# A change to a kernel

A Trainium2 kernel in Tile. Each change is traced through the code before it is run; then its result is given, and at the end why.

## The inputs

From the reference program:

~~~python
D_MODEL = 1024
BATCH = 1
SEQ = 128
DEPTH = 2
DEC_BATCH = 1
DEC_SEQ = 512
PAST_LEN = 128
GRID_W = 64
HEAD_DIM = 64
HQ_ATTN = D_MODEL // (2 * HEAD_DIM)
KV_ATTN = HQ_ATTN // 4
HQ_SWA = D_MODEL // (2 * HEAD_DIM)
KV_SWA = HQ_SWA // 4
WINDOW = 128
Q_BLOCK = 128
ROPE_THETA = 10000.0
RET_DK = 256
RET_DV = 512
RET_HEADS = D_MODEL // RET_DK
RET_CHUNK = 128
D_FF = 4 * D_MODEL
EPS = 1e-6
NEG_INF = -1e30
ADA_CHUNKS = 6
ATTN_Q_W = HQ_ATTN * HEAD_DIM
ATTN_KV_W = KV_ATTN * HEAD_DIM
SWA_Q_W = HQ_SWA * HEAD_DIM
SWA_KV_W = KV_SWA * HEAD_DIM
ATTN_SPLITS = [ATTN_Q_W, ATTN_Q_W + ATTN_KV_W, ATTN_Q_W + 2 * ATTN_KV_W,
               ATTN_Q_W + 2 * ATTN_KV_W + SWA_Q_W, ATTN_Q_W + 2 * ATTN_KV_W + SWA_Q_W + SWA_KV_W]
ATTN_IN_W = ATTN_Q_W + 2 * ATTN_KV_W + SWA_Q_W + 2 * SWA_KV_W
ATTN_OUT_W = ATTN_Q_W + SWA_Q_W
RET_QK_W = RET_HEADS * RET_DK
RET_V_W = RET_HEADS * RET_DV
RET_SPLITS = [RET_QK_W, 2 * RET_QK_W, 2 * RET_QK_W + RET_V_W]
~~~

The reference program's inputs, by name, type and shape:

~~~text
x_prompt: float32 [1, 128, 1024]
x_sample: float32 [1, 512, 1024]
c: float32 [1, 1024]
cache_l0_attn_k: float32 [1, 128, 2, 64]
cache_l0_attn_v: float32 [1, 128, 2, 64]
cache_l0_swa_k: float32 [1, 128, 2, 64]
cache_l0_swa_v: float32 [1, 128, 2, 64]
state_l1_ret_fwd: float32 [1, 4, 256, 512]
state_l1_ret_bwd: float32 [1, 4, 256, 512]
c_ctx: float32 [1024]
l0_ada_w: float32 [1024, 6144]
l0_ada_b: float32 [6144]
l0_norm_mix: float32 [1024]
l0_norm_mlp: float32 [1024]
l0_w_in: float32 [1024, 1536]
l0_q_norm: float32 [64]
l0_k_norm: float32 [64]
l0_sink: float32 [8]
l0_w_out: float32 [1024, 1024]
l0_mlp_w1: float32 [1024, 4096]
l0_mlp_w2: float32 [4096, 1024]
l1_ada_w: float32 [1024, 6144]
l1_ada_b: float32 [6144]
l1_norm_mix: float32 [1024]
l1_norm_mlp: float32 [1024]
l1_w_in: float32 [1024, 6144]
l1_ret_decay_fwd: float32 [4]
l1_ret_decay_bwd: float32 [4]
l1_ret_gn: float32 [4, 512]
l1_w_out: float32 [2048, 1024]
l1_mlp_w1: float32 [1024, 4096]
l1_mlp_w2: float32 [4096, 1024]
final_norm: float32 [1024]
~~~

## The kernel

This version passes the check below. Parts that the changes do not touch are left out, as marked.

~~~python
from contextlib import ExitStack
import concourse.bass as bass
import concourse.tile as tile
from concourse import mybir
F32 = mybir.dt.float32
F32R = mybir.dt.float32r
ACTF = mybir.ActivationFunctionType
ALU = mybir.AluOpType
AX = mybir.AxisListType
P = 128
NT = 640
HALF = 320
KT = 8
SUB = 1024
# ... lines 15 to 19 left out
    at, n = {}, 0
    for name, w in widths:
        at[name] = (n, n + w)
        n += w
    return at, n
VC, NVEC = columns(("cond", 16), ("nmix0", 16), ("nmlp0", 16), ("nmix1", 16), ("nmlp1", 16), ("nfin", 8),
                   ("adab", 192), ("gn", 16), ("qg", 1), ("kg", 1), ("sink", 8), ("dec", 8), ("pos", 2))
CC, NCON = columns(("ident", 128), ("blk", 128), ("perm", 128), ("cos", 512), ("sin", 512))
MC, NMASK = columns(("prev", 128), ("next", 128))
RC, NRC = columns(("row", 896), ("cosr", 8), ("sinr", 8), ("cosc", 64), ("sinc", 64))
def plan():
# ... lines 31 to 38 stand in the diff
        for u in range(4):
            ada(0, j, u)
    out += [("wout0", r, n) for r in range(2) for n in range(4)]
    def mlp(l):
        m = [("w1", l, n) for n in range(8)]
        for c in range(4):
            if c < 3:
                m.append(("w1", l, 8 * (c + 1)))
                m += [("w2", l, c, n) for n in range(8)]
                m += [("w1", l, 8 * (c + 1) + n) for n in range(1, 8)]
            else:
                m += [("w2o", l, r, n) for r in (6, 7) for n in range(4)]
        return m
    late = [(0, 5, u) for u in range(4)] + [(1, j, u) for j in (1, 0, 2, 4, 3, 5) for u in range(4)]
    m = mlp(0)
    for i in range(0, len(m), 2):
        out += m[i:i + 2]
        if i >= 2 and late:
            ada(*late.pop(0))
    assert not late
    q = [[("wq", h, 0), ("wq", h, 1), ("wk", h, 0), ("wk", h, 1)] for h in range(4)]
    for h in range(4):
# ... lines 61 to 63 left out
        if h < 3:
            out.append(q[h + 1][0])
        out += [("wout1", h, n) for n in range(4)]
    out += mlp(1)
    assert len(out) % 2 == 0
    for i, s in enumerate(out):
        if s[0] == "ada":
            assert i % 2 == s[4]
    return out
PLAN = plan()
# ... lines 74 to 79 left out
class Prog:
    def __init__(self, ctx, tc, ins, outs):
        self.tc, self.nc, self.ins, self.outs = tc, tc.nc, ins, outs
        pool = lambda name, bufs, **k: ctx.enter_context(tc.tile_pool(name=name, bufs=bufs, **k))
        self.const = pool("const", 1)
        self.wraw = pool("wraw", RAWS)
        self.wsp = pool("wsp", SLOTS)
        self.tmp = pool("tmp", 4)
        self.nrm = pool("nrm", 1)
        self.small = pool("small", 4)
        self.raws = {}
        self.dma_at = 16
        self.pos = 16
        self.live = []
        self.first = 0
        self.taken = 0
        self.held = 0
        self.later = []
    def fill(self):
        while self.dma_at < len(PLAN) and self.dma_at < (self.pos // 2 + RAWS) * 2:
            t = self.wraw.tile([P, 2 * SUB], F32, tag="wr", name="wr")
            i = self.dma_at
            self.nc.sync.dma_start(
                out=t.rearrange("p (s n) -> p s n", s=2),
                in_=self.ins["w"][i:i + 2].rearrange("s p n -> p s n"),
            )
            self.raws[i // 2] = t
            self.dma_at += 2
    def pump(self, n=1, ada_pe=False):
        nc = self.nc
        while n > 0 and self.pos < len(PLAN):
            i = self.pos
            what = PLAN[i]
            raw = self.raws[i // 2]
# ... lines 114 to 121 stand in the diff
                r = raw[:, (i % 2) * SUB:(i % 2 + 1) * SUB]
                hi = self.wsp.tile([P, SUB], F32R, tag="wh", name="wh")
                lo = self.wsp.tile([P, SUB], F32R, tag="wl", name="wl")
                nc.scalar.copy(hi, r)
                nc.vector.tensor_tensor(lo, r, hi.bitcast(F32), ALU.subtract)
                self.live.append((what, hi, lo))
                self.held += 1
# ... lines 129 to 134 stand in the diff
            self.pump()
        got, hi, lo = self.live.pop(0)
        assert got == what, (got, what)
# ... lines 138 to 145 stand in the diff
        def turn():
            for i in range(2):
                nc.tensor.transpose(ps[:, 256 + 2 * i:258 + 2 * i], acc[:2, 128 * i:128 * i + 128],
                                    self.ident[:2, :2])
            n = 8 * j + 2 * u
            b = VC["adab"][0] + 2 * (48 * l + n)
            nc.vector.tensor_tensor(
# ... lines 153 to 186 stand in the diff
                nc.tensor.matmul(
                    ps[0:2, 0:256], self.pick[:, 2 * c:2 * c + 2], acc[:, 256 * c:256 * c + 256],
# ... lines 189 to 195 stand in the diff
        return self.ps["pp"].tile([P, 1024], F32, tag="pp", name="pp")
    def modc(self, l, j):
        return self.mod[:, l, 16 * j:16 * j + 16]
    def gain(self, l, j, name):
        a = self.gains[l, j]
        self.nc.vector.scalar_tensor_tensor(a, self.modc(l, j), 1.0, self.vcol(name), ALU.add, ALU.mult)
        return a
    def vcol(self, name):
        return self.vec[:, VC[name][0]:VC[name][1]]
    def acc_new(self):
        return self.nrm.tile([P, HALF], F32, tag="acc", name="acc")
    def sq_acc(self, acc, kt, half):
        nc = self.nc
        x = self.xT[:, kt, HALF * half:HALF * half + HALF]
        if kt == 0:
            nc.scalar.activation(acc, x, ACTF.Square)
# ... lines 212 to 218 stand in the diff
        nc.scalar.activation(out, v, ACTF.Abs_reciprocal_sqrt)
# ... lines 220 to 259 stand in the diff
        for i in n:
            mm(out[i], wh, rh[i], start=start, stop=False)
        for i in n:
            mm(out[i], wh, rl[i], start=False, stop=False)
        for i in n:
            mm(out[i], wl, rh[i], start=False, stop=stop)
    def gemm(self, outs, halves, hi, lo, col, act, kts, ko, start=True, stop=True):
        for j, kt in enumerate(kts):
            c = col(j)
            sl = [slice(HALF * h, HALF * h + HALF) for h in halves]
            self.mm(
                outs, hi[:, c:c + P], lo[:, c:c + P], [act[:, kt, s] for s in sl], [act[:, ko + kt, s] for s in sl],
                start and j == 0, stop and j == len(kts) - 1,
            )
    def gemm_in(self, ps, hi, lo, ha, halves=(0, 1)):
        outs = [ps[:, 512 * h:512 * h + HALF] for h in halves]
        self.gemm(outs, halves, hi, lo, lambda j: P * j, ha, range(KT), KT)
    def both(self, ps):
        return ps.rearrange("p (b n) -> p b n", b=2)[:, :, :HALF]
    def two(self, t):
        return t.rearrange("p (b n) -> p b n", b=2)
    def residual(self, kt, half, ps, g):
        o = HALF * half
        for s, e, c in self.pieces(half):
            k = 2 * kt + c
            x = self.xT[:, kt, s:e]
            self.nc.vector.scalar_tensor_tensor(x, ps[:, s - o:e - o], g[:, k:k + 1], x, ALU.mult, ALU.add)
    def residual_both(self, kt, ps, g):
        for h in range(2):
# ... lines 289 to 295 stand in the diff
                    ws.append(self.take(*name))
                hi, lo = ws[i]
                ps = self.pp()
                for m in range(2):
# ... lines 300 to 321 stand in the diff
            epilogue(i, ps[i])
    def scope(self, name, side="right", bufs=1):
        s = ExitStack()
        p = s.enter_context(self.tc.tile_pool(name=name, bufs=bufs, side=side))
        return p, s.close
    def psums(self, name, **tags):
        s = ExitStack()
        return {t: s.enter_context(self.tc.tile_pool(name=name + t, bufs=b, space=bass.MemoryType.PSUM))
# ... lines 330 to 340 stand in the diff
        self.vec = c.tile([P, NVEC], F32, name="vec")
        nc.sync.dma_start(out=self.vec, in_=ins["vec"])
        self.ident = c.tile([P, P], F32, name="ident")
        nc.sync.dma_start(out=self.ident, in_=ins["con"][:, 0:P])
        self.xT = c.tile([P, KT, NT], F32, name="xT")
        self.ones = c.tile([P, P], F32, name="ones")
        nc.vector.memset(self.ones, 1.0 / 1024)
        self.eps = c.tile([P, 1], F32, name="eps")
        nc.vector.memset(self.eps, EPS)
        self.pick = c.tile([P, 4], F32, name="pick")
        nc.vector.memset(self.pick, 0.0)
        nc.vector.memset(self.pick[:, 0:1], 1.0)
        nc.vector.memset(self.pick[:, 3:4], 1.0)
        self.mod = c.tile([P, 2, 96], F32, name="mod")
        self.gains = {(l, j): c.tile([P, 16], F32, name=f"a{l}{j}") for l in range(2) for j in (1, 4)}
# ... lines 356 to 383 stand in the diff
        nc.gpsimd.dma_start(out=self.con, in_=ins["con"][:, P:NCON])
        self.kh = [kv.tile([P, 768], F32R, name=f"kh{i}") for i in range(4)]
# ... lines 386 to 402 stand in the diff
        close_att()
        self.close_ps()
        self.ps, self.close_ps = self.psums("pp1", pp=4)
        hp, self.close_ha = self.scope("ha1", side="left")
        self.ha = hp.tile([P, 16, NT], F32R, name="ha")
        a2, b2 = self.gain(0, 4, "nmlp0"), self.modc(0, 3)
        second = self.last_piece(
            [("wout0", 1, n) for n in range(4)], OView(self.g, 8), range(4), 4, self.modc(0, 2),
            lambda r, half: self.modulate(self.ha, a2, b2, r, half),
        )
        close_kv()
        return second
# ... lines 415 to 417 left out
    def put_k(self, r, g, cols):
        nc = self.nc
        for i in range(2):
            own, other = slice(64 * i, 64 * i + 64), slice(64 - 64 * i, 128 - 64 * i)
            kh, kl = self.kh[2 * g + i], self.kl[2 * g + i]
            nc.scalar.copy(kh[own, cols], r[own])
            nc.scalar.copy(kh[other, cols], r[own])
            nc.vector.tensor_tensor(kl[own, cols], r[own], kh[own, cols].bitcast(F32), ALU.subtract)
            nc.vector.tensor_copy(kl[other, cols], kl[own, cols].bitcast(F32))
    def ctx_kv(self):
        nc = self.nc
        for g in range(2):
            k = self.tmp.tile([P, NT], F32, tag="t", name="kc")
            nc.gpsimd.dma_start(out=k[:, :128], in_=self.ins["kctx"][g])
            nc.gpsimd.dma_start(out=k[:, 128:256], in_=self.ins["vctx"][g])
            self.put_k(k[:, :128], g, slice(640, 768))
            vc = self.two(k[:, 128:256])
            vh = self.v[:, 5, 2 * g:2 * g + 2, 0:64]
            nc.scalar.copy(vh, vc)
            nc.vector.tensor_tensor(self.v[:, 5, 2 * g:2 * g + 2, 64:128], vc, vh.bitcast(F32), ALU.subtract)
    def head_norm(self, ps, gain):
        nc = self.nc
        r = self.tmp.tile([P, NT], F32, tag="t", name="r")
        y = self.tmp.tile([P, NT], F32, tag="t", name="y")
        nc.scalar.activation(self.two(r), self.both(ps), ACTF.Square)
        ms = self.pp()
        for h in range(2):
            nc.tensor.matmul(ms[:, 512 * h:512 * h + HALF], self.cons("blk"), r[:, HALF * h:HALF * h + HALF],
                             start=True, stop=True)
        self.rsqrt(self.two(y), self.both(ms), self.two(r))
        nc.vector.scalar_tensor_tensor(self.two(r), self.both(ps), gain, self.two(y), ALU.mult, ALU.mult)
        return r, y
    def rope(self, r, t):
        nc = self.nc
        sw = self.pp()
        x = r[:, 128:NT]
        nc.tensor.matmul(sw[:, :512], self.cons("perm"), x, start=True, stop=True)
        nc.vector.tensor_tensor(x, x, self.cons("cos"), ALU.mult)
        nc.vector.tensor_tensor(t[:, :512], sw[:, :512], self.cons("sin"), ALU.mult)
        nc.vector.tensor_tensor(x, x, t[:, :512], ALU.add)
    def in_proj0(self, ha):
        nc = self.nc
        pend = None
        for n in (4, 5, 10, 11, 0, 1, 2, 3, 6, 7, 8, 9):
            hi, lo = self.take("win0", n)
            ps = self.pp()
            self.gemm_in(ps, hi, lo, ha)
            if pend is not None:
                self.in_epilogue0(*pend)
            self.done()
            pend = (n, ps)
        self.in_epilogue0(*pend)
    def in_epilogue0(self, n, ps):
        nc = self.nc
        g = int(n >= 6)
        if n in (5, 11):
            r = self.tmp.tile([P, NT], F32, tag="t", name="r")
            nc.scalar.copy(self.two(r), self.both(ps))
            nc.gpsimd.dma_start(out=self.outs["v0"][g], in_=r[:, :128])
            vt = self.pp()
# ... lines 478 to 480 left out
            for i in range(2):
                vh = self.v[:, 0:5, 2 * g + i, 0:64]
                src = s[:, :, 64 * i:64 * i + 64]
                nc.scalar.copy(vh, src)
                nc.vector.tensor_tensor(self.v[:, 0:5, 2 * g + i, 64:128], src, vh.bitcast(F32), ALU.subtract)
            return
        if g == 0:
            r, t = self.head_norm(ps, self.vcol("qg" if n < 4 else "kg"))
        else:
            r = self.tmp.tile([P, NT], F32, tag="t", name="r")
            t = self.tmp.tile([P, NT], F32, tag="t", name="t")
# ... lines 492 to 513 left out
    def spans(self, h, t):
        if h < 8:
            return [(128, 512, 0), (640, 128, 512)]
        b0, b1 = max(t - 1, 0), min(t + 1, 3)
# ... lines 518 to 521 left out
    def qk(self, h, t):
# ... lines 523 to 526 left out
        for k0, n, c in self.spans(h, t):
            ad = []
            if h >= 8 and k0 < 640:
# ... lines 530 to 532 left out
                if t < 3:
                    ad.append((128 * (t + 1 - b0), 128))
            self.scores(s[:, c:c + n], h, q, slice(k0, k0 + n), stop=not ad)
# ... lines 536 to 540 left out
    def t_step(self, h, b, ts, ps):
        pt = self.ps["t"].tile([P, 512], F32, tag="t", name="pt")
        for j, t in enumerate(ts):
            if h < 8:
                c = 128 * b
            else:
                b0, b1 = max(t - 1, 0), min(t + 1, 3)
                c = 128 * (b1 - b0 + 1) if b == 4 else 128 * (b - b0)
            self.nc.tensor.transpose(pt[:, 128 * j:128 * j + 128], ps[t][:, c:c + 128], self.ident)
        return pt[:, :128 * len(ts)]
    def pv_step(self, pv, h, i, b, ts, hi, lo):
        nc = self.nc
        c = slice(128 * ts[0], 128 * ts[-1] + 128)
# ... lines 554 to 556 left out
    def o_step(self, pv, h, o):
        nc = self.nc
        u = self.tmp.tile([P, NT], F32, tag="t", name="u")
        nc.scalar.copy(u[0:64, :512], pv[64:128])
        p0 = 64 * (h % 2)
        nc.vector.tensor_tensor(o[p0:p0 + 64], pv[0:64], u[0:64, :512], ALU.add)
# ... lines 563 to 568 left out
    def timeline(self, fill):
        nc = self.nc
        n = 16
        ps = {h: [] for h in range(n)}
        neg, den, es, turned, pvs = {}, {}, {}, {}, {}
# ... lines 574 to 578 left out
        for tau in range(-6, 5 * n + 2):
            self.tau = tau
            now, before, first = tile_at(tau), tile_at(tau - 1), tile_at(tau - 2)
# ... lines 582 to 589 left out
            if before:
                h, t = before
                p = self.attp.tile([P, NT], F32, tag="p", name="p", bufs=8)
                s = sc.pop(before)
                p = p[:, :s.shape[1]]
                den[before] = self.small.tile([P, 1], F32, tag="den", name="den")
                nc.scalar.activation(p, s, ACTF.Exp, bias=neg[before], scale=0.125, accum_out=den[before])
                if h >= 8:
                    es[before] = self.small.tile([P, 1], F32, tag="es", name="es")
                    b = VC["sink"][0] + h - 8
                    nc.scalar.activation(es[before], neg[before], ACTF.Exp, bias=self.vec[:, b:b + 1])
                ps[h].append(p)
            if cur:
                h, i = cur
                w = 128 * len(ts)
                hi = self.attp.tile([P, 512], F32R, tag="th", name="th", bufs=4)[:, :w]
                lo = self.attp.tile([P, 512], F32R, tag="tl", name="tl", bufs=4)[:, :w]
                nc.scalar.copy(hi, pt)
# ... lines 608 to 611 left out
            if first:
                h, t = first
                if h >= 8:
                    nc.vector.tensor_tensor(den[first], den[first], es.pop(first), ALU.add)
            if now:
                h, t = now
                neg[now] = self.small.tile([P, 1], F32, tag="neg", name="neg")
                if h < 8:
                    nc.vector.tensor_scalar(neg[now], mx, -0.125, None, ALU.mult)
                else:
                    nc.vector.tensor_scalar(neg[now], mx, -0.125, self.nsink[:, h - 8:h - 7], ALU.mult, ALU.min)
# ... lines 623 to 629 stand in the diff
            if last:
                h, i = last
                if i == 0:
                    pvs[h] = self.ps["v"].tile([P, 512], F32, tag="v", name="pv")
                    if h % 2 == 0:
                        o = self.attp.tile([P, 512], F32, tag="o", name="o")
                self.pv_step(pvs[h], h, i, *turned.pop(last))
                if i == 4:
                    self.o_step(pvs.pop(h), h, o)
                    ps[h] = None
            next(fill, None)
    def prompt(self, g):
        nc = self.nc
        mx, neg, den, es = self.smalls("mx", "neg", "den", "es")
        s = self.ps["t"].tile([P, 512], F32, tag="t", name="s")
        p = self.tmp.tile([P, NT], F32, tag="t", name="p")
        q = slice(0, 128)
# ... lines 647 to 650 left out
        nc.vector.tensor_scalar(neg, mx, -0.125, None, ALU.mult)
        if g >= 2:
            nc.vector.tensor_tensor(neg, neg, self.nsink[:, 4 * g - 8:4 * g - 4], ALU.min)
            b = VC["sink"][0] + 4 * g - 8
            nc.vector.tensor_tensor(es, neg, self.vec[:, b:b + 4], ALU.add)
            nc.scalar.activation(es, es, ACTF.Exp)
        for i in range(4):
            c = slice(128 * i, 128 * i + 128)
            nc.scalar.activation(p[:, c], s[:, c], ACTF.Exp, bias=neg[:, i:i + 1], scale=0.125,
                                 accum_out=den[:, i:i + 1])
        yield
        if g >= 2:
            nc.vector.tensor_tensor(den, den, es, ALU.add)
        nc.vector.reciprocal(den, den)
        for i in range(4):
            c = slice(128 * i, 128 * i + 128)
            nc.vector.tensor_scalar(p[:, c], p[:, c], den[:, i:i + 1], None, ALU.mult)
        yield
        pt = self.ps["t"].tile([P, 512], F32, tag="t", name="pt")
        for i in range(4):
            c = slice(128 * i, 128 * i + 128)
            nc.tensor.transpose(pt[:, c], p[:, c], self.ident)
        hi = self.attp.tile([P, 512], F32R, tag="th", name="th", bufs=4)
        lo = self.attp.tile([P, 512], F32R, tag="tl", name="tl", bufs=4)
        self.split(hi, lo, pt)
        yield
# ... lines 677 to 679 left out
        u = self.tmp.tile([P, NT], F32, tag="t", name="u")
        nc.scalar.copy(u[0:64, :512], pv[64:128])
        o = self.tmp.tile([P, NT], F32, tag="t", name="o")
# ... lines 683 to 685 left out
        for e in range(2):
            nc.vector.tensor_tensor(o3[64 * e:64 * e + 64], pv4[0:64, :, e], u4[0:64, :, e], ALU.add)
        yield
        gf = self.g[:, 4 * g:4 * g + 4, 0:128].rearrange("p (f e) n -> p f e n", e=2)
        self.split(gf[:, :, 0], gf[:, :, 1], o3)
        yield
    def attention(self, ap):
        nc, ins = self.nc, self.ins
        self.attp = ap
        self.nsink = ap.tile([P, 8], F32, name="nsink")
        nc.vector.tensor_scalar(self.nsink, self.vcol("sink"), -1.0, None, ALU.mult)
        self.identr = ap.tile([P, P], F32R, name="identr")
        nc.scalar.copy(self.identr, self.ident)
        self.mask = ap.tile([P, NMASK], F32R, name="mask")
        m = self.tmp.tile([P, NT], F32, tag="t", name="m")
        nc.gpsimd.dma_start(out=m[:, :NMASK], in_=ins["mask"])
        nc.scalar.copy(self.mask, m[:, :NMASK])
        self.ps, self.close_ps = self.psums("d", s=2, t=3, v=1)
        self.ada_ps = lambda: self.ps["t"].tile([P, 512], F32, tag="t", name="x")
        def ada(n):
            for _ in range(n):
# ... lines 707 to 716 stand in the diff
            g1 = self.modc(0, 2)
            for n in range(4):
                hi, lo = self.take("wout0", 0, n)
                for m in range(2):
                    for half in range(2):
                        x = self.ps["t"].tile([P, 512], F32, tag="t", name="x")
                        self.gemm([x[:, :HALF]], [half], hi, lo, lambda j: 256 * j + 128 * m,
                                  OView(self.g, 0), range(4), 4)
                        self.residual(2 * n + m, half, x[:, :HALF], g1)
                        if m and half:
                            self.done()
                        yield
        def wait(tau):
            while self.tau < tau:
                yield
        def fills():
            yield from self.prompt(0)
            yield from ada(8)
            yield from self.prompt(1)
            yield from ada(4)
            yield from wait(43)
            yield from out_piece()
            yield from self.prompt(2)
            yield from self.prompt(3)
        fill = fills()
        self.timeline(fill)
        for _ in fill:
            pass
        self.ada_ps = self.pp
    def mlp(self, l, second):
        nc = self.nc
        mp, close = self.scope(f"mlp{l}")
        g = mp.tile([P, 16, NT], F32R, name="g")
        g2 = self.modc(l, 5)
# ... lines 751 to 766 stand in the diff
            for n in range(8):
                ps = self.pp()
# ... lines 769 to 775 stand in the diff
            hi, lo = self.take("w2o", l, 6, n)
            for m in range(2):
                ps = self.pp()
                self.gemm([ps[:, :HALF], ps[:, 512:512 + HALF]], (0, 1), hi, lo, lambda j: 256 * j + 128 * m,
                          g, range(4), KT)
                if m:
                    self.done()
                self.residual_both(2 * n + m, ps, g2)
        if l == 0:
            a, b = self.gain(1, 1, "nmix1"), self.modc(1, 0)
            then = lambda r, half: self.modulate(self.ha, a, b, r, half)
        else:
            then = self.final
        second = self.last_piece([("w2o", l, 7, n) for n in range(4)], g, range(4, 8), KT, g2, then)
        close()
        return second
    def final(self, r, half):
        nc = self.nc
        s = slice(HALF * half, HALF * half + HALF)
        b = VC["nfin"][0]
        for kt in range(KT):
            x = self.xT[:, kt, s]
# ... lines 798 to 803 stand in the diff
        e, z, q = (rp.tile([P, 8], F32, name=n) for n in ("lse", "lsz", "lsq"))
        nc.vector.tensor_scalar(e, t, -1.0, None, ALU.mult)
        nc.vector.tensor_tensor(e, e, t, ALU.min)
        nc.scalar.activation(e, e, ACTF.Exp)
        nc.vector.tensor_scalar(z, e, 2.0, None, ALU.add)
        nc.vector.reciprocal(z, z)
        nc.vector.tensor_tensor(z, z, e, ALU.mult)
        nc.vector.tensor_tensor(q, z, z, ALU.mult)
        nc.vector.memset(e, 1.0 / 21)
        for k in range(19, 0, -2):
            nc.vector.tensor_tensor(e, e, q, ALU.mult)
            nc.vector.tensor_scalar(e, e, 1.0 / k, None, ALU.add)
        nc.vector.tensor_tensor(e, e, z, ALU.mult)
        nc.vector.tensor_scalar(lg, t, 0.0, None, ALU.min)
        nc.vector.scalar_tensor_tensor(lg, e, -2.0, lg, ALU.mult, ALU.add)
    def retention(self, second):
        nc, ins = self.nc, self.ins
        rp, close = self.scope("ret")
        self.rp = rp
        self.rc = rp.tile([P, NRC], F32, name="rc")
        nc.gpsimd.dma_start(out=self.rc, in_=ins["rc"])
        self.qk = rp.tile([P, 8, NT], F32R, name="qk")
        self.rv = rp.tile([P, 5, 2, 512], F32R, name="rv")
        self.at = rp.tile([P, 4, 2, 512], F32R, name="at")
# ... lines 828 to 835 left out
        self.log_sigmoid(self.lg, self.vcol("dec"))
        for d in range(2):
            c = slice(4 * d, 4 * d + 4)
            p = VC["pos"][0] + d
            nc.vector.tensor_scalar(self.wst[:, c], self.lg[:, c], self.vec[:, p:p + 1], None, ALU.mult)
# ... lines 841 to 850 stand in the diff
                self.qk_epilogue(i, ps)
            self.decays(h)
            self.values(h)
            self.new_states(h)
            self.ret_scores()
            self.ret_values(h)
            self.gate(h)
            if h < 3:
                ahead = self.pp()
                self.gemm_in(ahead, *self.take("wq", h + 1, 0), self.ha)
                self.done()
                for n in range(4):
                    hi, lo = self.take("wout1", h, n)
                    for m in range(2):
                        ps = self.pp()
                        self.gemm([ps[:, :HALF], ps[:, 512:512 + HALF]], (0, 1), hi, lo,
                                  lambda j: 256 * j + 128 * m, self.qk, range(4), 4)
                        if m:
                            self.done()
                        self.residual_both(2 * n + m, ps, g1)
                self.qk_epilogue(0, ahead)
        a, b = self.gain(1, 4, "nmlp1"), self.modc(1, 3)
        second = self.last_piece([("wout1", 3, n) for n in range(4)], self.qk, range(4), 4, g1,
                                 lambda r, half: self.modulate(self.ha, a, b, r, half))
        close()
        return second
# ... lines 877 to 879 left out
    def qk_epilogue(self, i, ps):
        nc = self.nc
        r = self.tmp.tile([P, NT], F32, tag="t", name="r")
        sw = self.tmp.tile([P, NT], F32, tag="t", name="sw")
        nc.scalar.copy(self.two(r), self.both(ps))
        nc.scalar.copy(self.two(sw[0:64]), self.both(ps[64:128]))
        nc.scalar.copy(self.two(sw[64:128]), self.both(ps[0:64]))
# ... lines 887 to 895 left out
        nc.vector.tensor_tensor(x, x, cos, ALU.mult)
        nc.vector.tensor_tensor(y, y, sin, ALU.mult)
        nc.vector.tensor_tensor(x, x, y, ALU.add)
        s = i if i < 2 else i + 2
        self.split(self.qk[:, s], self.qk[:, s + 2], r)
    def decays(self, h):
# ... lines 902 to 904 left out
        p = self.vec[:, VC["pos"][0] + 1:VC["pos"][0] + 2]
        for c in (slice(0, 448), slice(448, 896)):
            t = self.toep[:, c]
            a = self.tmp.tile([P, NT], F32, tag="t", name="a")[:, :448]
            nc.vector.tensor_scalar(a, row[:, c], p, 0.0, ALU.subtract, ALU.min)
            nc.vector.tensor_scalar(a, a, lb, -1.0, ALU.mult, ALU.mult)
            nc.vector.tensor_scalar(t, row[:, c], p, 0.0, ALU.subtract, ALU.max)
            nc.vector.scalar_tensor_tensor(t, t, lf, a, ALU.mult, ALU.add)
            nc.scalar.activation(t, t, ACTF.Exp)
        d = self.toep[:, 384:512]
        nc.vector.tensor_tensor(d, d, self.ident, ALU.add)
        nc.scalar.activation(self.decf, row[:, 384:], ACTF.Exp, bias=lf, scale=lf)
        nc.vector.tensor_scalar(self.decb, row[:, 384:], -1.0, 512.0, ALU.mult, ALU.add)
        nc.scalar.activation(self.decb, self.decb, ACTF.Exp, scale=lb)
    def values(self, h):
        nc = self.nc
        ps = [self.pp() for _ in range(3)]
        mm = nc.tensor.matmul
        for s in range(4):
            hi, lo = self.take("wv", h, s)
            for k in range(2):
                kt = 2 * s + k
                c = slice(512 * k, 512 * k + 512)
                for t in range(5):
                    out = ps[t // 2][:, 512 * (t % 2):512 * (t % 2) + 512]
                    q = slice(128 * t, 128 * t + 128)
                    mm(out, self.ha[:, kt, q], hi[:, c], start=kt == 0, stop=False)
                    mm(out, self.ha[:, kt, q], lo[:, c], start=False, stop=False)
                    mm(out, self.ha[:, KT + kt, q], hi[:, c], start=False, stop=kt == KT - 1)
            self.done()
# ... lines 935 to 942 left out
        ps = self.pp()
# ... lines 944 to 983 left out
    def ret_values(self, h):
# ... lines 985 to 989 left out
        for dv in range(4):
# ... lines 991 to 1012 left out
            else:
                sq = self.tmp.tile([P, NT], F32, tag="t", name="sq")
# ... lines 1015 to 1045 left out
def layout(a):
# ... lines 1047 to 1049 left out
    for s in PLAN:
        k = s[0]
        if k == "ada":
            _, l, j, u, half = s
# ... lines 1054 to 1102 left out
    at = np.where(p[:, None] % 64 < 32, t[None] // 64, t[None] % 64).astype(f)
# ... lines 1104 to 1120 left out
    ins = {"w": w, "vec": vec, "con": con, "mask": mask, "rc": rc, "x": x, "kctx": kctx, "vctx": vctx}
    return {k: np.ascontiguousarray(v) for k, v in ins.items()}
OUTS = {"y": (P, KT, NT), "k0": (2, P, P), "v0": (2, P, P), "st": (2, 4, 256, 512)}
def kernel(**inputs):
# ... lines 1125 to 1129 left out
    ins = {k: nc.dram_tensor(f"in_{k}", v.shape, mybir.dt.from_np(v.dtype), kind="ExternalInput").ap()
# ... lines 1131 to 1140 left out
~~~

## The check

Each version is built for the chip and then run in the instruction-level simulator with its race detector on. The run must end, and the outputs must be finite and agree with the reference within bounds. A version can fail by a data race, a semaphore race, a deadlock, NaN or inf, wrong values, a read of memory that it has not written, or a refusal by the build. The simulator fills memory that was never written with NaN and refuses most reads of bytes that still belong to an earlier tile. Tile gives a tile its slot at its first write; tiles of one tag take their slots in the order in which the code first writes them, while other ready work may be reordered; a deadlock over slots is found when the kernel is built. The race detector takes semaphore waits and drains, with what follows from them, as order. Queue order serves between TensorE's matmuls and transposes, except in the row-tile case below; on another engine it does not order a compute instruction's write after an earlier compute instruction's read, whatever the distance. It also counts as data races, when nothing orders them, two engines on one PSUM bank and 32-partition quadrant, reads included; two matmuls from different row tiles of one tiling mode into one bank and quadrant; and two Pool instructions in which different Q7 cores both read or both write the same 16 partitions, the cores being counted from each operand's start partition. A wait on an engine's compute instruction covers its earlier compute instructions. Most reads of SBUF or PSUM bytes last written under another tensor's name are refused, padding included.

## Change 1, to the kernel above

~~~diff
--- before.py
+++ after.py
@@ -31,8 +31,8 @@
     out = []
     def ada(l, j, u):
         out.extend([("ada", l, j, u, 0), ("ada", l, j, u, 1)])
-    for j in (1, 0):
-        for u in range(4):
+    for u in range(4):
+        for j in (1, 0):
             ada(0, j, u)
     out += [("win0", n) for n in (4, 5, 10, 11, 0, 1, 2, 3, 6, 7, 8, 9)]
     for j in (2, 4, 3):
@@ -114,8 +114,8 @@
             if what[0] == "ada":
                 if self.later:
                     return
-                (self.ada_pe if ada_pe else self.ada_dve)(raw, *what[1:4])
-                self.pos += 2
+                (self.ada_pe if ada_pe else self.ada_dve)(raw, *what[1:4], self.unit_done)
+                return
             else:
                 if self.held >= SLOTS:
                     return
@@ -129,6 +129,9 @@
                 self.pos += 1
             self.fill()
             n -= 1
+    def unit_done(self):
+        self.pos += 2
+        self.fill()
     def take(self, *what):
         while not self.live:
             self.flush()
@@ -138,8 +141,8 @@
         return hi, lo
     def done(self, n=1):
         self.held -= n
-        self.step()
         self.pump(2)
+        self.step(2)
     def ada_out(self, ps, acc, l, j, u):
         nc = self.nc
         nc.scalar.copy(acc[:2, 0:256], ps[0:2, 0:256])
@@ -153,34 +156,46 @@
                 self.mod[:, l, 2 * n:2 * n + 4], ps[:, 256:260], self.vec[:, b:b + 4], ALU.add
             )
         self.later.append(turn)
-    def step(self):
-        if self.later:
+    def step(self, n=1):
+        while n > 0 and self.later:
             self.later.pop(0)()
+            n -= 1
     def flush(self):
         while self.later:
             self.step()
-    def ada_pe(self, raw, l, j, u):
+    def ada_pe(self, raw, l, j, u, done):
         nc = self.nc
         acc = self.ada_tile.tile([P, 512], F32, tag="ada", name="acc")
         ps = self.ada_ps()
-        for kt in range(KT):
-            nc.tensor.matmul(
-                ps[0:2, 0:256], self.scond[:, 2 * kt:2 * kt + 2], raw[:, 256 * kt:256 * kt + 256],
-                start=kt == 0, stop=kt == KT - 1,
-            )
-        self.ada_out(ps, acc, l, j, u)
-    def ada_dve(self, raw, l, j, u):
+        def some(k):
+            def go():
+                for kt in (k, k + 1):
+                    nc.tensor.matmul(
+                        ps[0:2, 0:256], self.scond[:, 2 * kt:2 * kt + 2], raw[:, 256 * kt:256 * kt + 256],
+                        start=kt == 0, stop=kt == KT - 1,
+                    )
+                if k == 6:
+                    done()
+                    self.ada_out(ps, acc, l, j, u)
+            return go
+        self.later += [some(k) for k in range(0, KT, 2)]
+    def ada_dve(self, raw, l, j, u, done):
         nc = self.nc
         acc = self.ada_tile.tile([P, 512], F32, tag="ada", name="acc")
-        for kt in range(KT):
-            for c in range(2):
-                a = acc[:, 256 * c:256 * c + 256]
-                w = raw[:, 256 * kt:256 * kt + 256]
-                s = self.scond[:, 2 * kt + c:2 * kt + c + 1]
-                if kt == 0:
-                    nc.vector.tensor_scalar(a, w, s, None, ALU.mult)
-                else:
-                    nc.vector.scalar_tensor_tensor(a, w, s, a, ALU.mult, ALU.add)
+        def some(k):
+            def go():
+                for kt in (k, k + 1):
+                    for c in range(2):
+                        a = acc[:, 256 * c:256 * c + 256]
+                        w = raw[:, 256 * kt:256 * kt + 256]
+                        s = self.scond[:, 2 * kt + c:2 * kt + c + 1]
+                        if kt == 0:
+                            nc.vector.tensor_scalar(a, w, s, None, ALU.mult)
+                        else:
+                            nc.vector.scalar_tensor_tensor(a, w, s, a, ALU.mult, ALU.add)
+                if k == 6:
+                    done()
+            return go
         def add():
             ps = self.ada_ps()
             for c in range(2):
@@ -189,7 +204,7 @@
                     start=c == 0, stop=c == 1,
                 )
             self.ada_out(ps, acc, l, j, u)
-        self.later.append(add)
+        self.later += [some(k) for k in range(0, KT, 2)] + [add]
     def ada_ps(self):
         return self.pp()
     def pp(self):
@@ -212,7 +227,7 @@
         else:
             sq = self.tmp.tile([P, NT], F32, tag="t", name="sq")
             nc.scalar.activation(sq[:, :HALF], x, ACTF.Square)
-            nc.vector.tensor_tensor(acc, acc, sq[:, :HALF], ALU.add)
+            nc.gpsimd.tensor_tensor(acc, acc, sq[:, :HALF], ALU.add)
     def rsqrt(self, out, ps, v, scale=1.0):
         nc = self.nc
         nc.scalar.activation(v, ps, ACTF.Identity, bias=self.eps, scale=scale)
@@ -220,40 +235,31 @@
         nc.vector.tensor_tensor(v, v, out, ALU.mult)
         nc.vector.scalar_tensor_tensor(v, v, -0.5, out, ALU.mult, ALU.mult)
         nc.vector.scalar_tensor_tensor(out, v, 1.5, out, ALU.add, ALU.mult)
-    def rstd(self, acc):
-        ps = self.pp()
-        self.nc.tensor.matmul(ps[:, :HALF], self.ones, acc, start=True, stop=True)
+    def rstd(self, acc, ps):
+        self.nc.tensor.matmul(ps, self.ones, acc, start=True, stop=True)
         v = self.tmp.tile([P, NT], F32, tag="t", name="v")
         r = self.nrm.tile([P, HALF], F32, tag="rstd", name="rstd")
-        self.rsqrt(r, ps[:, :HALF], v[:, :HALF])
+        self.rsqrt(r, ps, v[:, :HALF])
         return r
     def pieces(self, half):
         return ((0, 128, 0), (128, HALF, 1)) if half == 0 else ((HALF, NT, 1),)
     def modulate(self, ha, a, b, r, half):
         nc = self.nc
-        o = HALF * half
-        def low(kt, t):
-            for s, e, c in self.pieces(half):
-                k = 2 * kt + c
-                nc.vector.scalar_tensor_tensor(
-                    ha[:, KT + kt, s:e], t[:, s - o:e - o], b[:, k:k + 1], ha[:, kt, s:e].bitcast(F32),
-                    ALU.add, ALU.subtract,
-                )
+        s = slice(HALF * half, HALF * half + HALF)
         last = None
-        for kt in range(KT):
-            t = self.tmp.tile([P, NT], F32, tag="t", name="t")
-            for s, e, c in self.pieces(half):
-                k = 2 * kt + c
-                nc.vector.scalar_tensor_tensor(
-                    t[:, s - o:e - o], self.xT[:, kt, s:e], a[:, k:k + 1], r[:, s - o:e - o], ALU.mult, ALU.mult
-                )
-            for s, e, c in self.pieces(half):
-                k = 2 * kt + c
-                nc.scalar.activation(ha[:, kt, s:e], t[:, s - o:e - o], ACTF.Identity, bias=b[:, k:k + 1])
+        for kt in range(KT + 1):
+            if kt < KT:
+                t = self.tmp.tile([P, NT], F32, tag="t", name="t")[:, :HALF]
+                nc.vector.tensor_tensor(t, self.xT[:, kt, s], r, ALU.mult)
+                for p, e, c in self.pieces(half):
+                    k = 2 * kt + c
+                    u = t[:, p - s.start:e - s.start]
+                    nc.scalar.activation(u, u, ACTF.Identity, bias=b[:, k:k + 1], scale=a[:, k:k + 1])
+                nc.scalar.copy(ha[:, kt, s], t)
             if last is not None:
-                low(kt - 1, last)
+                nc.vector.tensor_tensor(ha[:, KT + kt - 1, s], last, ha[:, kt - 1, s].bitcast(F32), ALU.subtract)
             last = t
-        low(KT - 1, last)
+            yield
     def mm(self, out, wh, wl, rh, rl, start, stop):
         mm = self.nc.tensor.matmul
         n = range(len(out))
@@ -289,7 +295,7 @@
             self.residual(kt, h, ps[:, 512 * h:512 * h + HALF], g)
     def last_piece(self, names, act, kts, ko, g, modulate):
         ws = []
-        acc = None
+        acc = mod = None
         for half in range(2):
             for i, name in enumerate(names):
                 if half == 0:
@@ -300,22 +306,25 @@
                     self.gemm([ps[:, 512 * m:512 * m + HALF]], [half], hi, lo,
                               lambda j: 256 * j + 128 * m, act, kts, ko)
                 if half == 1:
+                    if i == 0:
+                        mod = modulate(self.rstd(acc, self.pp()[:, :HALF]), 0)
                     self.done()
-                    if i == 0:
-                        modulate(self.rstd(acc), 0)
+                    for _ in range(2 if i < 3 else 9):
+                        next(mod, None)
                 if i == 0:
                     acc = self.acc_new()
                 for m in range(2):
                     self.residual(2 * i + m, half, ps[:, 512 * m:512 * m + HALF], g)
                     self.sq_acc(acc, 2 * i + m, half)
-        return lambda: modulate(self.rstd(acc), 1)
+        return lambda room: modulate(self.rstd(acc, room), 1)
     def first_group(self, names, ha, second, epilogue):
         w = [self.take(*n) for n in names]
         ps = [self.pp() for _ in names]
         for i in range(len(names)):
             self.gemm_in(ps[i], *w[i], ha, (0,))
             if i == 0:
-                second()
+                for _ in second(ps[-1][:, 512:512 + HALF]):
+                    pass
         for i in range(len(names)):
             self.gemm_in(ps[i], *w[i], ha, (1,))
             self.done()
@@ -330,11 +339,11 @@
                 for t, b in tags.items()}, s.close
     def run(self):
         with self.tc.manual_schedule():
-            self.boot()
-            second = self.layer0()
+            second = self.layer0(self.boot())
             second = self.mlp(0, second)
             second = self.retention(second)
-            self.mlp(1, second)()
+            for _ in self.mlp(1, second)(self.pp()[:, :HALF]):
+                pass
     def boot(self):
         nc, ins = self.nc, self.ins
         c = self.const
@@ -356,28 +365,72 @@
         self.scond = c.tile([P, 16], F32, name="scond")
         nc.scalar.activation(self.scond, self.vcol("cond"), ACTF.Silu)
         self.ps, self.close_ps = self.psums("pp0", pp=4)
-        bp, close = self.scope("boot")
-        self.ada_tile, close_tiles = self.scope("adab", bufs=4)
+        hp, self.close_ha = self.scope("ha0", side="left")
+        ha = hp.tile([P, 16, NT], F32R, name="ha")
+        bp, close = self.scope("boot", bufs=5)
+        self.ada_tile = bp
+        xn = bp.tile([P, KT, NT], F32, name="xn", bufs=1)
         raw = []
-        for i in range(8):
-            t = bp.tile([P, 2 * SUB], F32, name=f"b{i}")
+        for k in range(0, KT, 4):
+            nc.sync.dma_start(out=self.xT[:, k:k + 4, :], in_=ins["x"][:, k:k + 4, :])
+        def load(i):
+            t = bp.tile([P, 2 * SUB], F32, name="raw")
             nc.sync.dma_start(out=t.rearrange("p (s n) -> p s n", s=2),
                               in_=ins["w"][2 * i:2 * i + 2].rearrange("s p n -> p s n"))
             raw.append(t)
-            if i in (1, 3):
-                k = 4 * (i // 2)
-                nc.sync.dma_start(out=self.xT[:, k:k + 4, :], in_=ins["x"][:, k:k + 4, :])
-        self.fill()
+        for i in range(5):
+            load(i)
+        acc, r = (bp.tile([P, NT], F32, name=k, bufs=1) for k in ("acc", "r"))
+        for kt in range(KT):
+            sq = acc
+            if kt:
+                sq = self.tmp.tile([P, NT], F32, tag="t", name="sq")
+            nc.scalar.activation(sq, self.xT[:, kt], ACTF.Square)
+            if kt:
+                nc.vector.tensor_tensor(acc, acc, sq, ALU.add)
+        nop = lambda: None
+        a1, b1 = self.gains[0, 1], self.modc(0, 0)
+        g1 = self.vcol("nmix0")
+        last = None
+        def low(kt, t):
+            nc.vector.tensor_tensor(ha[:, KT + kt], t, ha[:, kt].bitcast(F32), ALU.subtract)
         for i in range(8):
-            (self.ada_dve if i % 2 else self.ada_pe)(raw[i], *PLAN[2 * i][1:4])
-            if i % 2:
-                self.step()
-                self.step()
-        self.flush()
-        close_tiles()
+            self.ada_pe(raw[i], *PLAN[2 * i][1:4], nop)
+            if i % 2 == 0:
+                self.step(4)
+                if i + 5 < 8:
+                    load(i + 5)
+                continue
+            self.flush()
+            if i + 5 < 8:
+                load(i + 5)
+            if i == 3:
+                self.fill()
+            if i == 1:
+                ps = self.pp()
+                for h in range(2):
+                    nc.tensor.matmul(ps[:, 512 * h:512 * h + HALF], self.ones, acc[:, HALF * h:HALF * h + HALF],
+                                     start=True, stop=True)
+                v = self.tmp.tile([P, NT], F32, tag="t", name="v")
+                self.rsqrt(self.two(r), self.both(ps), self.two(v))
+                for kt in range(KT):
+                    nc.vector.tensor_tensor(xn[:, kt], self.xT[:, kt], r, ALU.mult)
+            for kt in (i - 1, i):
+                c = slice(2 * kt, 2 * kt + 2)
+                nc.vector.scalar_tensor_tensor(a1[:, c], self.modc(0, 1)[:, c], 1.0, g1[:, c], ALU.add, ALU.mult)
+                t = xn[:, kt]
+                for p, e, k in ((0, 128, 2 * kt), (128, NT, 2 * kt + 1)):
+                    nc.scalar.activation(t[:, p:e], t[:, p:e], ACTF.Identity, bias=b1[:, k:k + 1],
+                                         scale=a1[:, k:k + 1])
+                nc.scalar.copy(ha[:, kt], t)
+                if last:
+                    low(*last)
+                last = (kt, t)
+        low(*last)
         close()
         self.ada_tile = self.nrm
-    def layer0(self):
+        return ha
+    def layer0(self, ha):
         nc, ins = self.nc, self.ins
         kv, close_kv = self.scope("kv")
         self.con = kv.tile([P, NCON - P], F32, name="con")
@@ -386,17 +439,9 @@
         self.kl = [kv.tile([P, 768], F32R, name=f"kl{i}") for i in range(4)]
         self.v = kv.tile([P, 6, 4, 128], F32R, name="v")
         self.g = kv.tile([P, 16, NT], F32R, name="gq")
-        a1, b1 = self.gain(0, 1, "nmix0"), self.modc(0, 0)
-        hp, close_ha = self.scope("ha0", side="left")
-        ha = hp.tile([P, 16, NT], F32R, name="ha")
-        for half in range(2):
-            acc = self.acc_new()
-            for kt in range(KT):
-                self.sq_acc(acc, kt, half)
-            self.modulate(ha, a1, b1, self.rstd(acc), half)
         self.ctx_kv()
         self.in_proj0(ha)
-        close_ha()
+        self.close_ha()
         self.close_ps()
         ap, close_att = self.scope("att", side="left")
         self.attention(ap)
@@ -623,7 +668,10 @@
             if first:
                 h, t = first
                 nc.vector.reciprocal(den[first], den[first])
-                nc.gpsimd.tensor_scalar(ps[h][t], ps[h][t], den.pop(first), None, ALU.mult)
+                if t % 2:
+                    nc.scalar.mul(ps[h][t], ps[h][t], den.pop(first))
+                else:
+                    nc.vector.tensor_scalar(ps[h][t], ps[h][t], den.pop(first), None, ALU.mult)
             if cur:
                 nc.vector.tensor_tensor(lo, pt, hi.bitcast(F32), ALU.subtract)
             last = divmod(tau - 1, 5) if 0 <= tau - 1 < 5 * n else None
@@ -707,10 +755,9 @@
                 if PLAN[self.pos][0] != "ada":
                     return
                 self.pump(1, ada_pe=True)
-                yield
-                yield
-                self.step()
-                yield
+                while self.later:
+                    self.step()
+                    yield
         def out_piece():
             self.flush()
             self.pump(SLOTS)
@@ -751,16 +798,17 @@
         def hidden(n, ps):
             r = mp.tile([P, NT], F32, tag="r", name="r", bufs=2)
             s = mp.tile([P, NT], F32, tag="s", name="s", bufs=2)
+            self.step(1)
             nc.scalar.activation(self.two(r), self.both(ps), ACTF.Relu)
-            nc.vector.tensor_tensor(s, r, r, ALU.mult)
+            nc.scalar.activation(s, r, ACTF.Square)
             self.split(g[:, n], g[:, KT + n], s)
         def w1(n):
             ps = self.pp()
             self.gemm_in(ps, *self.take("w1", l, n), self.ha)
             self.done()
             return ps
-        self.first_group([("w1", l, n) for n in range(3)], self.ha, second, hidden)
-        for n in range(3, 8):
+        self.first_group([("w1", l, n) for n in range(4)], self.ha, second, hidden)
+        for n in range(4, 8):
             hidden(n, w1(n))
         for c in range(3):
             ahead = w1(8 * (c + 1))
@@ -769,7 +817,9 @@
                 self.gemm_in(ps, *self.take("w2", l, c, n), g)
                 self.done()
                 self.residual_both(n, ps, g2)
+                self.step(1)
             hidden(0, ahead)
+            self.step(2)
             for n in range(1, 8):
                 hidden(n, w1(8 * (c + 1) + n))
         for n in range(4):
@@ -798,6 +848,7 @@
             nc.vector.scalar_tensor_tensor(x, x, self.vec[:, b + kt:b + kt + 1], r, ALU.mult, ALU.mult)
             if kt % 2:
                 nc.sync.dma_start(out=self.outs["y"][:, kt - 1:kt + 1, s], in_=self.xT[:, kt - 1:kt + 1, s])
+            yield
     def log_sigmoid(self, lg, t):
         nc = self.nc
         rp = self.rp
@@ -841,10 +892,10 @@
         nc.scalar.activation(self.wst, self.wst, ACTF.Exp)
         nc.vector.tensor_scalar(self.wst, self.wst, 0.0625, None, ALU.mult)
         g1 = self.modc(1, 2)
-        names = [("wq", 0, 0), ("wq", 0, 1), ("wk", 0, 0)]
+        names = [("wq", 0, 0), ("wq", 0, 1), ("wk", 0, 0), ("wk", 0, 1)]
         self.first_group(names, self.ha, second, self.qk_epilogue)
         for h in range(4):
-            for i in range(3 if h == 0 else 1, 4):
+            for i in range(1, 4) if h else ():
                 ps = self.pp()
                 self.gemm_in(ps, *self.take("wq" if i < 2 else "wk", h, i % 2), self.ha)
                 self.done()
~~~

### Trace

1. The main hunks.
- PLAN: the 16 boot ada entries go u-outer, j-inner.
- `pump`/`unit_done`: an ada unit is only queued; `pos` moves when its last piece runs.
- `done`: pump first, then `step(2)`.
- `ada_pe`/`ada_dve`: cut into four closures on `later`; dve adds `add`.
- `sq_acc`: the add goes to Pool. `rstd`: takes a PSUM room.
- `modulate`: a generator, with ACT applying scale and bias.
- `last_piece`: interleaves that generator. `first_group`: the room is `ps[-1][:, 512:832]`.
- boot/layer0: a fused norm, `raw` with 5 buffers, `xn`, `ha0` opened earlier.
- timeline: the probability scaling moves from Pool to ACT/DVE. `ada(n)`: one piece per yield.
- mlp: Square on ACT, more `step` calls, first_group of 4 names. Retention: also 4. `final`: yields.

2. PLAN order against boot. For i=0..7 the unit is `PLAN[2*i][1:4]`, so u=i//2 and j=1,0. `ada_out` fills mod columns 16j+4u to +4, which are kt 2u and 2u+1. After odd i the loop handles kt i-1 and i: i=1 gives 0,1; i=3 gives 2,3; i=7 gives 6,7. `layout` walks the same PLAN. Closed: every `a1`/`b1` column is written before it is read.

3. Boot buffers. Loads 0..4 fill the five `raw` buffers. At i=0 `step(4)` emits all eight matmuls on raw 0 before `load(5)`; at i=1 `flush` precedes `load(6)`; at i=2 `step(4)` precedes `load(7)`. Even i leaves `turn` in `later`, and the next odd `flush` runs it first. `acc` is written full width by Square at kt=0, before the ones matmul. `ps` is one of four pp tiles and the ada tiles drain. Closed by `self.flush()`.

4. Boot space. Persistent bytes: vec 1264, ident 512, xT 20480, ones 512, mod 768 and small pieces give about 23.9 KB; tmp 4*2560=10240; nrm 4608; small about 512. Sum about 39.3 KB. Boot adds ha 40960, xn 20480, raw 40960, ada 10240, acc and r 5120: about 157 KB before wraw and wsp. These are RAWS and SLOTS times 8192 bytes, and their values are left out.
They can be bounded by the unchanged attention phase: kv holds 5120+24576+12288+40960=82944, and in_proj0 adds ha 40960. With 39.3 KB that is about 163.2 KB. The Trainium skill gives about 208 KiB usable (212992), leaving about 49.8 KB, which is six 8 KiB buffers. So RAWS+SLOTS is at most 6. `last_piece` holds four weights through both halves, so SLOTS is at least 4. Hence SLOTS is 4 or 5. Boot then needs about 206 KB, which fits.

5. Does `modulate` run out of tmp slots (4) when interleaved? After i=0, kt 1's tile is live; two `sq` tiles follow, then kt 2's tile: four. The kt 1 tile is last read right after kt 2's tile is written, freeing its slot for kt 3. The generator yields nine times and is advanced 2+2+2+9. `acc_new` comes after `rstd(acc, ...)`. Closed.

6. Pool add and the scaling. `acc` and `sq` are SBUF, full 128 partitions, so each core stays on its own 16. `scalar.mul` takes a [P,1] scale, legal on ACT. The ada pieces in attention keep one `t` bank out of three for six yields; `prompt` is not running during `ada(n)`, and pt can use the other two. Closed if slots come from a free pool.

7. Room in `first_group`. `ps[-1]` is first written by the ones matmul in its second bank, read once by ACT `Identity`, and later overwritten by a half-1 gemm with `start`. Tile orders that write after the read, and the half-0 gemm is in the other bank. Closed.

8. PSUM slots in `first_group`. pp tiles are [P,1024] F32, two banks, and `pp=4` fills all eight. With four names, all four slots are written by the half-0 gemms, and none is read out before its own `epilogue`. Can a queued ada `add`, which does `ps = self.ada_ps()` (pp again), run before `epilogue(0)` reads `ps[0]`?
PLAN near there: wout0 1 (four), w1 0, 1, 2, 3, ada(0,5,0), w1 4, 5, ada(0,5,1).

9. SLOTS=4. In `last_piece` half 1 each `done` frees one and pumps one: w1 0, 1, 2. The fourth pumps w1 3 and, with n=1 left, meets the ada; `later` is empty, so `ada_dve` queues four pieces plus `add`, and `step(2)` runs two. `first_group` takes its four from `live`, so there is no flush. At i=0, `done` has `pump` return on the nonempty `later`; `step(2)` runs the last two pieces. Then `hidden(0, ps[0])` begins with `self.step(1)`, which is `add`, before `nc.scalar.activation(self.two(r), self.both(ps), ACTF.Relu)`.

10. SLOTS=5. w1 0 is already live. The third `done` pumps w1 3 and queues the unit, with two pieces run; the fourth runs the other two. `later` is `[add]`. At i=0 of `first_group`, `done` pumps w1 4 and 5, and `step(2)` runs `add` and `turn`, again before the Relu on `ps[0]`.
(SLOTS=6 would run `add` in `last_piece` and the next one only at i=1, after one slot is free; the sum in step 4 excludes it.)

11. What the fifth tile waits for. `add` issues a matmul into a new pp tile, needing a release; the earliest is `ps[0]`, after Relu. `ada_out` then issues `nc.scalar.copy(acc[:2, 0:256], ps[0:2, 0:256])` on ACT, ahead of that Relu. The Trainium skill states ACT is strict FIFO. So Relu stands behind the copy, the copy waits for the matmul, and the matmul waits for Relu's read to release the slot. PE too is stopped at that matmul. The old group of three left the fourth slot for this tile. The cycle holds if the written order is kept, which `manual_schedule()` indicates; a scheduler that lifted Relu ahead would escape it.

12. Other places. Retention's group of four has no ada left: 28 late units fit into 31 pairs of the first mlp. mlp(1) has none either. In the w2 loop, `ahead`, `ps` and ada make three tiles. Closed.

13. Weighing. No wrong value, race or unwritten read was found. The one fault is the slot cycle at the start of layer 0's mlp, met with either SLOTS value that fits. The expected result is a deadlock, found at the build; the remaining doubt is the unseen SLOTS and the freedom to reorder.

Verdict before the run: it deadlocks (chance of passing: 27 in 100).

### Result

The version deadlocked.

~~~text
DeadlockException: Deadlock detected!
Tile pp_4387 (needed by I-4388, InstMatmult from kernel.py::202) is waiting for a slot of tag 'pp' (without tag= or offset=, a tile's tag is its name) of pool 'pp1pp' (bufs=4); all of that tag's slots are held by pp_4203, pp_4204, pp_4205, pp_4206.
Tile wr_4427 (needed by I-4428, InstDMACopy from kernel.py::102) is waiting for a slot of tag 'wr' (without tag= or offset=, a tile's tag is its name) of pool 'wraw' (bufs=2); all of that tag's slots are held by wr_4166, wr_4383.
If the tiles on a line above must be live at the same time, raise bufs= for their tag or give some of them another tag.
  line 1184, in kernel: with tile.TileContext(nc) as tc:
~~~

## Trying a fix

Step 11's cycle, by step 9's SLOTS=4 route: pp_4387 and I-4388 are the first matmul of `add`, queued before Relu reads pp_4203; bufs=2 fixes RAWS at 2. wr_4427 is a follower, its slots awaiting work behind that cycle. `self.step(1)` must follow Relu.

~~~diff
--- before.py
+++ after.py
@@ -799,6 +799,6 @@
             r = mp.tile([P, NT], F32, tag="r", name="r", bufs=2)
             s = mp.tile([P, NT], F32, tag="s", name="s", bufs=2)
+            nc.scalar.activation(self.two(r), self.both(ps), ACTF.Relu)
             self.step(1)
-            nc.scalar.activation(self.two(r), self.both(ps), ACTF.Relu)
             nc.scalar.activation(s, r, ACTF.Square)
             self.split(g[:, n], g[:, KT + n], s)
~~~

Relu now frees `ps[0]` before `add` asks for it, with all four names kept. `turn` then runs at i=1; the next unit's `add` comes in `done` at i=3, with three group tiles already read. No space is added. In the w2 loop three pp tiles are live at most. Retention and the second mlp, which no run of this version has reached, remain the main doubt. Chance of passing: 77 in 100.

The patched version passed the check.

The run confirms that moving `self.step(1)` below the Relu breaks the cycle; the later parts pass too. SLOTS=4 is still inferred, and the patched version was not run on a chip. The patch cures the fault. All four names stay, and `add` merely loses its place ahead of that Relu. `first_group` still calls `self.done()` before `epilogue`; by step 10, SLOTS=5 would bring the cycle back there.

## Why change 1 failed

The rule, from the message, is that a tile waits until one of the slots of its tag is free. So, while every `pp` slot is held, work that asks for a further `pp` tile must not stand, on an engine that runs in order, ahead of the read that frees one.

In the starting kernel `first_group` of the mlp held three tiles, and the fourth slot took the ada tile. The fourth name removed that spare slot.

On a chip. The build stops while the instructions are being ordered, so no program exists and nothing reaches a chip.

The trace in hindsight. Steps 9 and 11 decide it, and they hold: `add` comes before the Relu on `ps[0]`, with four tiles held. The verdict was right.

Step 5 says "two `sq` tiles follow"; after i=0 only kt 1 makes one, since kt 0 writes `acc` directly, so kt 2's tile is the third, not the fourth. Step 6 says "for six yields"; four pieces and `turn` make five. Neither touches the finding.

Steps 4, 9 and 10 reasoned around the left-out RAWS and SLOTS. With RAWS known from the message, step 4's bound of six leaves SLOTS at 4, so step 9's path ran and step 10's did not. The two ids between I-4384, which by the numbering is the load into `wr_4383`, and `pp_4387` fit `r` and `s` of `hidden`, taken just before `add`. Step 11's doubt about a scheduler lifting the Relu is settled by the deadlock.

To carry over. When a group grows to hold every slot of a tag, check whether deferred work called inside the group, before its first tile is read out, takes another tile of that tag.
